# A change to a kernel

A Trainium2 kernel in raw Bass. Each change is traced through the code before it is run; then its result is given, and at the end why.

## The inputs

From the reference program:

~~~python
D_MODEL = 1024
BATCH = 1
SEQ = 256
DEPTH = 4
CHUNK = 64
N_MIXERS = 3
N_LAYERS_A = (DEPTH + 2) // 3
N_LAYERS_B = (DEPTH + 1) // 3
N_LAYERS_C = DEPTH // 3
RMS_EPS = 1e-6
N_MOD = 6
D_FF = -(-8 * D_MODEL // (3 * 256)) * 256
M_D_INNER = 2 * D_MODEL
M_HEAD_DIM = 64
M_HEADS = M_D_INNER // M_HEAD_DIM
M_GROUPS = 8
M_D_STATE = 128
M_D_CONV = 4
M_CONV_DIM = M_D_INNER + 2 * M_GROUPS * M_D_STATE
M_D_IN_PROJ = M_D_INNER + M_CONV_DIM + M_HEADS
R_HEAD_DIM = 64
R_HEADS = D_MODEL // R_HEAD_DIM
R_DECAY_LORA = max(32, int(round(1.8 * D_MODEL ** 0.5 / 32)) * 32)
R_AAA_LORA = max(32, int(round(1.8 * D_MODEL ** 0.5 / 32)) * 32)
R_GATE_LORA = max(32, int(round(0.6 * D_MODEL ** 0.8 / 32)) * 32)
R_GN_EPS = 64e-5
F_HEAD_DIM = 64
F_HEADS = D_MODEL // F_HEAD_DIM
Q_BLOCK = 128
kernel_name = 'hybrid_ssd_rwkv7_fox_adaln_trunk'
~~~

The reference program's inputs, by name, type and shape:

~~~text
x: float32 [1, 256, 1024]
c: float32 [1, 1024]
ada_w: float32 [4, 1024, 6144]
ada_b: float32 [4, 6144]
norm1_w: float32 [4, 1024]
norm2_w: float32 [4, 1024]
ffn_w1: float32 [4, 1024, 2816]
ffn_w3: float32 [4, 1024, 2816]
ffn_w2: float32 [4, 2816, 1024]
m_in_w: float32 [2, 1024, 6176]
m_conv_w: float32 [2, 4, 4096]
m_conv_b: float32 [2, 4096]
m_dt_bias: float32 [2, 32]
m_A_log: float32 [2, 32]
m_D: float32 [2, 32]
m_norm_w: float32 [2, 2048]
m_out_w: float32 [2, 2048, 1024]
r_mix: float32 [1, 6, 1024]
r_w_rkv: float32 [1, 3, 1024, 1024]
r_w0: float32 [1, 1024]
r_w1: float32 [1, 1024, 64]
r_w2: float32 [1, 64, 1024]
r_a0: float32 [1, 1024]
r_a1: float32 [1, 1024, 64]
r_a2: float32 [1, 64, 1024]
r_g1: float32 [1, 1024, 160]
r_g2: float32 [1, 160, 1024]
r_k_k: float32 [1, 1024]
r_k_a: float32 [1, 1024]
r_r_k: float32 [1, 16, 64]
r_lnx_w: float32 [1, 1024]
r_lnx_b: float32 [1, 1024]
r_out_w: float32 [1, 1024, 1024]
f_qkvf_w: float32 [1, 1024, 3088]
f_fgate_b: float32 [1, 16]
f_q_norm_w: float32 [1, 64]
f_k_norm_w: float32 [1, 64]
f_out_w: float32 [1, 1024, 1024]
~~~

## The kernel

This version passes the check below. Parts that the changes do not touch are left out, as marked.

~~~python
from contextlib import ExitStack
import math
import numpy as np
import concourse.bass as bass
from concourse import mybir
ALU = mybir.AluOpType
ACT = mybir.ActivationFunctionType
AX = mybir.AxisListType
F32 = mybir.dt.float32
F32R = mybir.dt.float32r
P = 128
D = 1024
S = 256
DEPTH = 4
KD = D // P
TT = S // P
NB = 512
DFF = 2816
KF = DFF // P
# ... lines 20 to 25 left out
R_H = 16
# ... lines 27 to 34 left out
SLOT = 2 * UNIT
RING = 3
# ... lines 37 to 46 stand in the diff
    COL[_n] = _at
    _at += _r
# ... lines 49 to 55 stand in the diff
def vector_parts():
    out = []
    for name, n in VECTORS:
        r = 0
        while r < n:
            at = COL[name] + r
# ... lines 62 to 65 left out
def trunk(nc, t, out):
    with ExitStack() as ctx:
        def sb(name, shape):
            return ctx.enter_context(nc.sbuf_tensor(name, shape, F32))
        def sem(name):
            return ctx.enter_context(nc.semaphore(name))
        base = -(-nc.sbuf_base // 32) * 32
        ARENA = 25600
# ... lines 74 to 76 left out
        def part(name, off, *shape):
# ... lines 78 to 80 left out
        gate = sb("gate", [P, 2, D])
        vcol = sb("vcol", [P, NVEC])
        mcol = sb("mcol", [P, 32])
        nsc = sb("nsc", [P, 2, KD])
        ident = sb("ident", [P, P])
        ones = sb("ones", [P, P])
        halves = sb("halves", [P, P])
        upto = sb("upto", [P, 384])
        after = sb("after", [P, P])
# ... lines 90 to 95 left out
        small = sb("small", [P, 8])
# ... lines 97 to 110 left out
        g_hi = part("g_hi", 2048, KF, S)
        g_lo = part("g_lo", 7680, KF, S)
        y_hi = part("y_hi", 4096, M_KT, S)
        y_lo = part("y_lo", 0, M_KT, S)
        o_hi = part("o_hi", 6144, KD, S)
        o_lo = part("o_lo", 14592, KD, S)
# ... lines 117 to 119 left out
        def carve(off, *dims):
            n = int(np.prod(dims))
            assert off + n <= ARENA, (off, n)
            v = arena[:, off:off + n]
            if len(dims) == 2:
                v = v.rearrange("p (a b) -> p a b", a=dims[0])
            elif len(dims) == 3:
                v = v.rearrange("p (a b c) -> p a b c", a=dims[0], b=dims[1])
            elif len(dims) == 4:
                v = v.rearrange("p (a b c d) -> p a b c d", a=dims[0], b=dims[1], c=dims[2])
            return v
# ... lines 131 to 137 stand in the diff
        scT = carve(12288, M_G, 384)
        dec = carve(15360, 3, 384)
# ... lines 140 to 155 left out
        def unsplit(name, off, *shape):
# ... lines 157 to 162 stand in the diff
        r_GH = carve(18432, NE, 2, CH)
        r_F2 = carve(22528, KD, HD)
# ... lines 165 to 174 left out
        act_full, act_free = sem("act_bank_full"), sem("act_bank_free")
        dve_full, dve_free = sem("dve_bank_full"), sem("dve_bank_free")
        aux_full, aux_free = sem("aux_bank_full"), sem("aux_bank_free")
        acc_full, acc_free = sem("acc_full"), sem("acc_free")
        act_step, dve_step, pool_step = sem("act_step"), sem("dve_step"), sem("pool_step")
        landed = [sem(f"slot_landed{i}") for i in range(RING)]
        ada_used, unit_used, raw_used = sem("ada_slot_used"), sem("unit_used"), sem("raw_slot_used")
        hi_ready, split_ready = sem("unit_hi_ready"), sem("unit_split_ready")
# ... lines 183 to 193 stand in the diff
        xbc_silu, seg_ready, a_ready, gmat_ready = sem("xbc_silu"), sem("seg_ready"), sem("log_decay_ready"), sem("gmat_ready")
        z_ready, yz_ready, sq_ready, rs_ready, yn_ready = (sem("z_ready"), sem("yz_ready"), sem("sq_ready"),
                                                          sem("rs_ready"), sem("yn_ready"))
        yn_done = sem("yn_done")
        f_sq, f_rs, f_qk = sem("fox_sq"), sem("fox_rs"), sem("fox_qk_ready")
        f_max, f_exp, f_norm = sem("fox_max"), sem("fox_exp"), sem("fox_norm")
        xs_ready = sem("rwkv_xs_ready")
        r_v2a, r_a2v = sem("rwkv_dve_to_act"), sem("rwkv_act_to_dve")
        r_v2p, r_a2p, ns_ready = sem("rwkv_dve_to_pe"), sem("rwkv_act_to_pe"), sem("rwkv_ns_ready")
        out_landed = sem("out_landed")
        block = ctx.enter_context(nc.Block())
        loads, key_of = [], {}
        def add(key, *parts):
            key_of[key] = len(loads)
            loads.append(parts)
        def slot(n):
            return ring[:, n % RING, :]
        def rows(w, n0, nn):
            return w[:, n0:n0 + nn].rearrange("(k p) n -> p k n", p=P)
        unit_of, n_units = {}, [0]
# ... lines 214 to 217 left out
        def load_ada(l, i):
            m, k = divmod(i, 4)
            add(("ada", l, i), (slice(0, SLOT), t["ada_w"][l][256 * k:256 * k + 256, m * D:(m + 1) * D].rearrange(
                "(k p) n -> p k n", p=P), P, D))
        def load_cols(how, key, w, n0):
# ... lines 223 to 239 stand in the diff
            if l % 3 == 0:
                o = l // 3
                for i in range(16):
# ... lines 243 to 254 stand in the diff
                    (slice(1024, 2048), t["r_w2"][0], (0, 64), 0),
                    (slice(1024, 2048), t["r_a2"][0], (64, 128), 0))
                add(("g1",), (slice(0, 1280), rows(t["r_g1"][0], 0, LORA_G), P, LORA_G))
# ... lines 258 to 263 stand in the diff
                    load_down(add, ("rout",), t["r_out_w"][0], i)
# ... lines 265 to 270 stand in the diff
        def unit_view(n, u):
# ... lines 272 to 277 stand in the diff
        arrive_at, total = [], [0] * RING
        for n, parts in enumerate(loads):
# ... lines 280 to 282 left out
        release = {}
# ... lines 284 to 290 left out
        def _(pe):
            jobs = {"act": 0, "dve": 0, "aux": 0}
            def open_bank(who):
                n = jobs[who]
                if n >= 2:
                    pe.wait_ge(act_free if who == "act" else dve_free, n - 1)
                return (psum_act if who == "act" else psum_dve)[n % 2]
            def close_bank(who, last):
                jobs[who] += 1
                last.then_inc(act_full if who == "act" else dve_full, 1)
                return jobs[who]
# ... lines 302 to 335 left out
            def mm(o, l, r, start=True, stop=True):
                return nc.tensor.matmul(o, l, r, start=start, stop=stop, skip_group_check=True)
# ... lines 338 to 357 left out
            def down(key, nk, lhs, ready=None, splits=True):
                d = count["down"]
                count["down"] += 1
                if d:
                    pe.wait_ge(acc_free, 4 * d)
                for k in range(nk):
                    if ready:
                        ready(k)
                    if splits:
                        w = next_unit()
                    elif k % 2 == 0:
                        n = arrive(pe, (*key, k // 2))
                    for tt in range(TT):
                        for nh in range(2):
                            o, ns = psum_acc[tt * 2 + nh][:, :], slice(nh * NB, (nh + 1) * NB)
                            if splits:
                                last = mm3(o, lhs(k, tt), (w[0][:, ns], w[1][:, ns]), k == 0, k == nk - 1)
                            else:
                                last = mm(o, lhs(k, tt), slot(n)[:, (k % 2) * D:(k % 2 + 1) * D][:, ns], k == 0, k == nk - 1)
                            if k == nk - 1:
                                last.then_inc(acc_full, 1)
                    if splits:
                        if k < nk - 1:
                            unit_read(last)
                        else:
                            unit_release.append((acc_full, 4 * d + 4))
                    elif k == nk - 1:
                        release[n] = (acc_full, 4 * d + 4)
                    elif k % 2:
                        count["raw"] += 1
                        last.then_inc(raw_used, 1)
                        release[n] = (raw_used, count["raw"])
# ... lines 390 to 410 left out
            def narrow(width):
                b = open_bank("dve")
                for tt in range(TT):
                    for k in range(KD):
# ... lines 415 to 436 stand in the diff
                for j in range(4):
# ... lines 438 to 452 left out
            def ffn(l):
                note(("ffn", l))
# ... lines 455 to 462 stand in the diff
                narrow(M_H)
# ... lines 464 to 481 left out
                for h in range(M_H + 4):
                    if h < M_H:
                        pe.wait_ge(seg_ready, (M_H + R_H) * o + h + 1)
# ... lines 485 to 498 left out
                def square_sums(g):
                    pe.wait_ge(sq_ready, M_G * o + g + 1)
                    b = open_bank("act")
                    mm(b[:, 0:256], ones[:, :], sqz[:, 2 * g, :], True, False)
                    close_bank("act", mm(b[:, 0:256], ones[:, :], sqz[:, 2 * g + 1, :], False, True))
# ... lines 504 to 509 stand in the diff
                    note(("zdone", o, i))
# ... lines 511 to 516 left out
            def fox():
# ... lines 518 to 529 left out
                for i in range(4):
                    b = open_bank("dve")
                    for u in range(2):
# ... lines 533 to 537 left out
                        if u == 0:
# ... lines 539 to 544 stand in the diff
                    if h < R_H:
# ... lines 546 to 562 left out
                    if h >= 4 and h % 2 == 0:
# ... lines 564 to 566 left out
                        for q in range(2):
                            hh, oo = 2 * p + q, slice(HD * q, HD * q + HD)
                            mm(b[oo, 0:256], fv[:, 0, hh * HD:(hh + 1) * HD], fpT[:, hh % 4, 0:256], True, False)
# ... lines 570 to 576 stand in the diff
                w1 = slot(n)[:, 0:512].rearrange("p (k c) -> p k c", k=KD)
                a1 = slot(n)[:, 512:1024].rearrange("p (k c) -> p k c", k=KD)
# ... lines 579 to 613 left out
                for i in range(4):
# ... lines 615 to 617 left out
                    for j in range(4):
                        pe.wait_ge(r_a2p, j + 1)
                        b = open_bank("act")
                        close_bank("act", mm(b[:, :], halves[:, :], arena[:, 4096 + NB * j:4096 + NB * (j + 1)]))
# ... lines 622 to 627 stand in the diff
                    b = open_bank("act")
# ... lines 629 to 661 left out
                def each(who, pair, lh, rh):
                    b, last = open_two(who), [None, None]
                    for turn in range(2):
                        for e in range(8):
                            for s in range(2):
                                pr = half(turn ^ s)
                                E = 8 * (2 * pair + s) + e
# ... lines 669 to 673 left out
                pe.wait_ge(acc_free, 4 * count["down"])
# ... lines 675 to 712 left out
                for pair in range(2):
                    read_out("dve", zj[pair])
                    for hf, who in enumerate(("act", "dve")):
                        b, last = open_two(who), [None, None]
                        for turn in range(2):
                            for e in range(4):
                                for s in range(2):
                                    pr = half(turn ^ s)
                                    E = 8 * (2 * pair + s) + 4 * hf + e
# ... lines 722 to 739 left out
                G, H = by_entry(r_GH[:, :, 0, :]), by_entry(r_GH[:, :, 1, :])
# ... lines 741 to 803 left out
            for v in range(NVT):
                r = min(P, NVEC - v * P)
# ... lines 806 to 830 stand in the diff
            counts = {}
            job = [0]
            def tell(ins, s=dve_step, hold=True):
                counts[s.name] = counts.get(s.name, 0) + 1
                ins.then_inc(s, 1)
                if hold:
                    dve.wait_ge(s, counts[s.name])
            def take():
                dve.wait_ge(dve_full, job[0] + 1)
                return psum_dve[job[0] % 2]
            def give(ins):
                job[0] += 1
                ins.then_inc(dve_free, 1)
                dve.wait_ge(dve_free, job[0])
# ... lines 845 to 848 left out
            def give_aux(ins):
                aux[0] += 1
                ins.then_inc(aux_free, 1)
# ... lines 852 to 854 left out
            def col(name, i, n=1):
                return vcol[:, COL[name] + i:COL[name] + i + n]
            def wide(name, i, n=KD):
                return col(name, i, n).unsqueeze(2).broadcast_to([P, n, S])
# ... lines 859 to 880 stand in the diff
                if not rwkv_done[0]:
                    until = min(until, before_rwkv)
                while at["load"] < len(loads):
                    n = at["load"]
                    if n in unit_of:
                        while at["unit"] < unit_of[n] + 2:
                            u = at["unit"]
                            if u >= until:
                                return
                            dve.wait_ge(hi_ready, u + 1)
                            raw = unit_view(n, u - unit_of[n])
                            o = w_lo[:, u % UNITS, :]
                            hi = w_hi[:, u % UNITS, :].bitcast(F32)
                            if len(raw.shape) == 3:
                                o, hi = (v.rearrange("p (k c) -> p k c", k=KD) for v in (o, hi))
                            tell(V.tensor_tensor(o, raw, hi, ALU.subtract), split_ready, hold=False)
# ... lines 897 to 925 stand in the diff
                norms[0] += 1
                splits = (l, which) != (1, 0)
# ... lines 928 to 930 left out
                for j in range(4):
                    if j % 2:
                        b = take()
                        for u in range(2):
                            k = 2 * j + u
                            ins = V.tensor_scalar(hT[:, k, :], b[:, u * S:(u + 1) * S], nsc[:, which, k:k + 1],
# ... lines 937 to 952 left out
            def residual(g):
                for tt in range(TT):
                    for nh in range(2):
                        b = psum_acc[2 * tt + nh]
                        dve.wait_ge(acc_full, 4 * res[0] + 2 * tt + nh + 1)
# ... lines 958 to 961 left out
            def ffn(l):
                f0 = first_unit("up", l, 0, 0)
                def low(i):
                    v = slice(2 * i, 2 * i + 2)
                    dve.wait_ge(g_hi_ready, KF // 2 * l + i + 1)
                    tell(V.tensor_tensor(flat(g_lo[:, v, :]), gx[:, i % 3, :], flat(g_hi[:, v, :]).bitcast(F32), ALU.subtract), g_split, hold=False)
                stream(f0 + UNITS)
                for i in range(KF // 2):
# ... lines 970 to 972 left out
                    give(V.tensor_tensor(gx[:, i % 3, :], gx[:, i % 3, :], b[:, :], ALU.mult))
# ... lines 974 to 979 stand in the diff
                f0 = first_unit("xbc", o, 0)
# ... lines 981 to 989 left out
                for j in range(16):
# ... lines 991 to 993 left out
                    for tap in range(1, 4):
                        sft = 3 - (3 - tap)
                        for u in range(2):
                            c = 2 * j + u
                            w = col("m_conv_w", o * 128 + (3 - tap) * 32 + c)
                            ins = V.scalar_tensor_tensor(out=xbcT[:, c, sft:S], in0=b[:, u * S:(u + 1) * S - sft], scalar=w,
# ... lines 1000 to 1008 left out
                for j in range(8):
                    b = take()
                    for tt in range(TT):
                        ins = V.tensor_tensor(xd[:, tt, 256 * j:256 * j + 256].rearrange("p (h d) -> p h d", h=4),
# ... lines 1013 to 1043 left out
                m0 = first_unit("mout", o, 0)
# ... lines 1045 to 1049 left out
                    gated(g)
                stream(m0 + UNITS)
# ... lines 1052 to 1057 stand in the diff
                dve.wait_ge(qkw_landed, 16 * 4)
                tell(V.tensor_scalar(qkw[:, 0:1], qkw[:, 0:1], HD ** -0.5, None, ALU.mult))
# ... lines 1060 to 1066 left out
                for i in range(8):
                    stream(f0 + 2 * i + 2 + UNITS)
                    dve.wait_ge(f_rs, i + 1)
                    m, j = i // 4, i % 4
# ... lines 1071 to 1079 stand in the diff
                    tell(V.reciprocal(fst[:, 3, :, h], fst[:, 2, :, h]))
                    for blk, r in enumerate((slice(0, P), slice(P, 384))):
                        tell(V.tensor_scalar(flg[:, h % 4, r], flg[:, h % 4, r], fst[:, 3, blk, h:h + 1], None, ALU.mult), f_norm if blk else dve_step)
                for h in range(R_H + 4):
                    if h < R_H:
# ... lines 1085 to 1087 left out
                        for blk, r in enumerate((slice(0, P), slice(P, 384))):
                            ins = V.tensor_tensor_reduce(flg[:, h % 4, r], b[:, r], neg[:, r], 1.0, -3e38, ALU.add, ALU.max,
                                                         fst[:, 0, blk, h:h + 1])
                            give(ins) if blk else tell(ins)
# ... lines 1092 to 1102 stand in the diff
                rs = r_hid[:, 2, :]
# ... lines 1104 to 1108 left out
                waits = [0, 0, m0 + 1, m0 + 2, 0, 0]
# ... lines 1110 to 1115 left out
                dve.wait_ge(act_free, m0 + 11)
# ... lines 1117 to 1119 left out
                for j in range(4):
                    b = take()
# ... lines 1122 to 1127 stand in the diff
                tell(V.tensor_tensor(flat(r_xsA), flat(r_xsA), flat(r_xsB), ALU.mult))
                tell(V.scalar_tensor_tensor(out=r_xsB[:, :, :], in0=r_a[:, :, :], scalar=-1.0, in1=wide("r_k_a", 0), op0=ALU.add, op1=ALU.mult))
# ... lines 1130 to 1135 left out
                tell(V.tensor_tensor(r_a[:, :, :], r_a[:, :, :], wide("r_r_k", 0), ALU.mult), r_v2p)
                tell(V.tensor_tensor(flat(r_k), flat(r_k), flat(r_xsB), ALU.mult))
# ... lines 1138 to 1143 stand in the diff
                    give(V.tensor_tensor(v, v, b[:, :], ALU.mult))
# ... lines 1145 to 1224 left out
                for j in range(4):
# ... lines 1226 to 1228 left out
                    for u in range(2):
                        k = 2 * j + u
                        tell(V.tensor_scalar(r_k[:, k, :], r_k[:, k, :], col("r_lnx_w", k), col("r_lnx_b", k), ALU.mult, ALU.add))
                    tell(V.tensor_tensor(v, v, flat(r_v[:, 2 * j:2 * j + 2, :]), ALU.add))
# ... lines 1233 to 1246 stand in the diff
                    rwkv()
# ... lines 1248 to 1260 stand in the diff
            counts = {}
            job = [0]
            def tell(ins, s=act_step):
                counts[s.name] = counts.get(s.name, 0) + 1
                ins.then_inc(s, 1)
                act.wait_ge(s, counts[s.name])
            def take():
                act.wait_ge(act_full, job[0] + 1)
                return psum_act[job[0] % 2]
            def give(ins):
                job[0] += 1
                ins.then_inc(act_free, 1)
                act.wait_ge(act_free, job[0])
            def flat(v):
                return v.rearrange("p a b -> p (a b)")
            def col(name, i):
                return vcol[:, COL[name] + i:COL[name] + i + 1]
            at = [0, 0]
            split_loads = sorted(unit_of)
            rwkv_done = [False]
            def stream(until):
                if not rwkv_done[0]:
                    until = min(until, before_rwkv)
                while at[0] < min(until, n_units[0]):
                    u = at[0]
                    n = split_loads[u // 2]
                    if u % 2 == 0:
                        act.wait_ge(landed[n % RING], arrive_at[n])
                    if u >= UNITS:
                        act.wait_ge(*unit_release[u - UNITS])
                    o = w_hi[:, u % UNITS, :]
                    raw = unit_view(n, u % 2)
                    if len(raw.shape) == 3:
                        o = o.rearrange("p (k c) -> p k c", k=KD)
                    tell(A(o, raw, ACT.Copy), hi_ready)
                    at[0] += 1
# ... lines 1297 to 1299 left out
            def norm(l, which):
                if norms[0] == 0:
                    act.wait_ge(x_landed, 16)
                for tt in range(TT):
                    for nh in range(2):
                        if norms[0]:
                            act.wait_ge(acc_free, 4 * norms[0] - 3 + 2 * tt + nh)
                        r = slice(nh * NB, (nh + 1) * NB)
                        tell(A(xn[:, tt, r], x[:, tt, r], ACT.Square, accum_out=small[:, nh:nh + 1]))
# ... lines 1309 to 1315 stand in the diff
                        k = 2 * j + u
                        ins = A(hT[:, k, :], b[:, u * S:(u + 1) * S], ACT.Identity, scale=nsc[:, which, k:k + 1],
# ... lines 1318 to 1322 left out
            def ffn(l):
                f0 = first_unit("up", l, 0, 0)
# ... lines 1325 to 1327 left out
                for i in range(KF // 2):
                    stream(f0 + 4 * i + UNITS)
                    b = take()
                    if i >= 3:
                        act.wait_ge(g_split, KF // 2 * l + i - 2)
# ... lines 1333 to 1343 left out
            def mamba(o):
                f0 = first_unit("xbc", o, 0)
# ... lines 1346 to 1419 left out
            def fox():
# ... lines 1421 to 1451 left out
                for h in range(R_H + 2):
# ... lines 1453 to 1459 left out
                    if h >= 2:
                        hh = h - 2
                        b = take()
                        if hh >= 4:
                            p = (hh - 4) // 2
                            act.wait_ge(dve_full, d0 + min(2 * p + 5, R_H) + p + 1)
                        give(A(fpT[:, hh % 4, :], b[:, 0:384], ACT.Copy))
                stream(first_unit("fout", 0) + KD + UNITS - 1)
            def rwkv():
# ... lines 1469 to 1514 left out
                for j in range(4):
                    b = take()
                    for q in range(2):
                        E = 16 * (j // 2) + 8 * q + 4 * (j % 2)
                        ins = A(r_KU[:, E:E + 4, 0, :].rearrange("p (k t) d -> p t k d", t=TT),
# ... lines 1520 to 1559 left out
            act.dma_start(rowb[:, 144:208], t["m_D"].rearrange("a h -> (a h)").partition_broadcast(P)).then_inc(d_landed, 16)
# ... lines 1561 to 1565 left out
            for v in range(NVT):
                b = take()
# ... lines 1568 to 1573 stand in the diff
                if l % 3 == 0:
# ... lines 1575 to 1583 left out
        def _(pool):
            G = nc.gpsimd
            n = [0]
            def done(ins):
                n[0] += 1
                ins.then_inc(pool_step, 1)
                pool.wait_ge(pool_step, n[0])
            def select(v, pattern, base, mult, fill=0.0, op=ALU.is_ge):
                done(G.affine_select(out=v, in_=v, compare_op=op, fill=fill, base=base, pattern=pattern, channel_multiplier=mult))
# ... lines 1593 to 1600 stand in the diff
            done(G.memset(halves[0:64, 0:64], 1.0))
# ... lines 1602 to 1628 left out
            G.memset(small[:, 6:7], 0.0).then_inc(consts, 1)
            pool.wait_ge(d_landed, 16)
# ... lines 1631 to 1644 stand in the diff
            for n, parts in enumerate(loads):
                if n == RING:
                    sp.dma_start(x[:, :, :], t["x"][0].rearrange("(t p) d -> p t d", p=P)).then_inc(x_landed, 16)
                if n >= RING:
                    sp.wait_ge(*release[n - RING])
# ... lines 1650 to 1655 left out
            sp.wait_ge(acc_free, 8 * DEPTH)
# ... lines 1657 to 1677 left out
~~~

## The check

Each version is built for the chip and then run in the instruction-level simulator with its race detector on. The run must end, and the outputs must be finite and agree with the reference within bounds. A version can fail by a data race, a semaphore race, a deadlock, NaN or inf, wrong values, a read of memory that it has not written, or a refusal by the build. The simulator fills memory that was never written with NaN and refuses most reads of bytes that still belong to an earlier tile.

## Change 1, to the kernel above

~~~diff
--- before.py
+++ after.py
@@ -37,10 +37,11 @@
 UNITS = 5
 NADA = 24
 EARLY = 4
+MIXER_REDUCED = {8: 2, 10: 3, 13: 4}
 NEG = -1e30
 VECTORS = [("c", KD), ("norm1_w", 4 * KD), ("norm2_w", 4 * KD), ("m_conv_w", 256), ("m_conv_b", 64),
            ("m_norm_w", 32), ("r_mix", 48), ("r_w0", 8), ("r_a0", 8), ("r_k_k", 8), ("r_k_a", 8),
-           ("r_r_k", 8), ("r_lnx_w", 8), ("r_lnx_b", 8)]
+           ("r_r_k", 8), ("r_lnx_w", 8), ("r_lnx_b", 8), ("ada_b", 192)]
 COL = {}
 _at = 0
 for _n, _r in VECTORS:
@@ -49,7 +50,7 @@
 NVEC = _at
 NVT = -(-NVEC // P)
 N_ROWS = 3
-VEC_LAYOUT = {"c": "a d -> (a d)", "norm1_w": "a d -> (a d)", "norm2_w": "a d -> (a d)", "m_conv_w": "a b d -> (a b d)",
+VEC_LAYOUT = {"c": "a d -> (a d)", "ada_b": "a d -> (a d)", "norm1_w": "a d -> (a d)", "norm2_w": "a d -> (a d)", "m_conv_w": "a b d -> (a b d)",
               "m_conv_b": "a d -> (a d)", "m_norm_w": "a d -> (a d)", "r_mix": "a b d -> (a b d)", "r_r_k": "a b d -> (a b d)"}
 for _n in ("r_w0", "r_a0", "r_k_k", "r_k_a", "r_lnx_w", "r_lnx_b"):
     VEC_LAYOUT[_n] = "a d -> (a d)"
@@ -131,7 +132,7 @@
         vrow = carve(8192, NVT, P)
         xn = carve(0, TT, D)
         gx = carve(13312, 3, NB)
-        ada = carve(ARENA - 6144, 6144)
+        ada = carve(ARENA - 4096, 4, D)
         xbcT = carve(0, 32, S)
         xd = carve(8192, TT, M_IN)
         sqz = carve(8192, M_KT, S)
@@ -157,6 +158,7 @@
             return nc.alloc_sbuf_tensor_at(name, [P, *shape], F32, offset=w_base + 4 * off)
         NE = 2 * R_H
         r_before, r_upto, r_P = (unsplit(nm, 2048 * i, NE, CH) for i, nm in enumerate(("r_before", "r_upto", "r_P")))
+        r_ada = unsplit("r_ada", 0, 2, D)
         r_KU = unsplit("r_KU", 6144, NE, 2, CH)
         r_Z = carve(16384, NE, CH)
         r_N, r_Ns, r_X = (carve(18432 + 2048 * i, NE, CH) for i in range(3))
@@ -183,11 +185,13 @@
         h_hi_ready, h_split, g_hi_ready, g_split = sem("h_hi_ready"), sem("h_split"), sem("g_hi_ready"), sem("g_split")
         ident_ready = sem("identity_ready")
         wn_split = sem("narrow_weight_split")
-        ada_zero, ada_bias = sem("ada_zeroed"), sem("ada_bias_landed")
+        gate_landed = [sem(f"gate_bias_landed{g}") for g in range(2)]
+        vcol_ready = sem("vectors_ready")
         consts, vec_landed, x_landed, row_landed = sem("consts"), sem("vectors_landed"), sem("x_landed"), sem("rows_landed")
         first_tap = sem("conv_first_tap")
         c_landed, qkw_landed, d_landed, dskip_ready = sem("c_landed"), sem("qk_norm_landed"), sem("d_skip_landed"), sem("d_skip_ready")
-        cond_ready, mod_ready = sem("cond_ready"), sem("mod_ready")
+        cond_ready = sem("cond_ready")
+        mod_ready = [sem(f"mod_ready{i}") for i in range(2)]
         x_ready, rstd_ready, xn_ready = sem("x_ready"), sem("rstd_ready"), sem("xn_ready")
         wdt_landed = sem("narrow_weight_landed")
         dt_e, decay_ready = sem("dt_e"), sem("decay_rates_ready")
@@ -223,17 +227,29 @@
             how(key, (slice(0, SLOT), rows(w, n0, 256), P, 256))
         def load_down(how, key, w, i):
             how((*key, i), (slice(0, SLOT), w[256 * i:256 * i + 256, :].rearrange("(k p) n -> p k n", p=P), P, D))
+        def ffn_parts(l):
+            parts = [(l, 5)] + ([(1, 3)] if l == 0 else [])
+            return parts + ([(l + 1, 0), (l + 1, 1)] if l + 1 < DEPTH else [])
+        def ffn_reduced(l):
+            parts = ffn_parts(l)
+            at_k = [2 + 2 * i for i in range(len(parts))]
+            if len(parts) > 1:
+                at_k[-1] = 19
+            return list(zip(at_k, parts))
         def load_ffn(l):
-            pending = list(range(NADA)) if l + 1 < DEPTH else []
+            parts = ffn_parts(l)
+            pending = [(pl, 4 * m + k) for pl, m in parts for k in range(4)]
+            n_up = len(pending) - (4 if len(parts) > 1 else 0)
+            spots = [1 + i * 20 // n_up for i in range(n_up)]
             for i in range(KF // 2):
                 for m, w in enumerate(("ffn_w1", "ffn_w3")):
                     load_cols(split, ("up", l, i, m), t[w][l], i * 256)
-                    if pending and i and not (m and i % 4 == 3):
-                        load_ada(l + 1, pending.pop(0))
+                    if 2 * i + m in spots:
+                        load_ada(*pending.pop(0))
             for i in range(KF // 2):
                 load_down(split, ("down2", l), t["ffn_w2"][l], i)
-                if pending:
-                    load_ada(l + 1, pending.pop(0))
+                if i % 2 and pending:
+                    load_ada(*pending.pop(0))
         for i in range(8):
             load_ada(0, i)
         for l in range(DEPTH):
@@ -243,12 +259,11 @@
                     load_cols(split, ("xbc", o, i), t["m_in_w"][o], M_IN + i * 256)
                 for i in range(8):
                     load_cols(split, ("z", o, i), t["m_in_w"][o], i * 256)
-                    if l == 0:
-                        load_ada(0, 8 + i)
+                    load_ada(l, 8 + i)
                 for i in range(8):
                     load_down(split, ("mout", o), t["m_out_w"][o], i)
-                    if l == 0:
-                        load_ada(0, 16 + i)
+                    if i < 4:
+                        load_ada(l, 16 + i)
             elif l % 3 == 1:
                 add(("lora",), (slice(0, 512), rows(t["r_w1"][0], 0, LORA), P, LORA),
                     (slice(512, 1024), rows(t["r_a1"][0], 0, LORA), P, LORA),
@@ -258,6 +273,8 @@
                 for j in (1, 0, 2):
                     for i in range(4):
                         load_cols(add, ("rkv", j, i), t["r_w_rkv"][0, j], i * 256)
+                        if j < 2:
+                            load_ada(1, 8 + i if j else 16 + i)
                 add(("g2",), (slice(0, 1024), t["r_g2"][0, 0:128], (0, 128), 0),
                     (slice(1024, 2048), t["r_g2"][0, 128:160], (0, 32), 0))
                 for i in range(4):
@@ -265,6 +282,10 @@
             else:
                 for i in range(12):
                     load_cols(split, ("qkv", i), t["f_qkvf_w"][0], i * 256)
+                    if i % 3 < 2:
+                        load_ada(2, 8 + i // 3 * 2 + i % 3)
+                for i in range(4):
+                    load_ada(2, 16 + i)
                 for i in range(4):
                     load_down(split, ("fout",), t["f_out_w"][0], i)
             load_ffn(l)
@@ -272,6 +293,14 @@
             if loads[n][0][3] == 256:
                 return slot(n).rearrange("p (k c) -> p k c", k=KD)[:, :, u * P:(u + 1) * P]
             return slot(n)[:, u * UNIT:(u + 1) * UNIT]
+        ada_order = [key[1:] for key in key_of if key[0] == "ada"]
+        ada_place = {key: i for i, key in enumerate(ada_order)}
+        assert all(ada_place[l, 4 * m + 3] == ada_place[l, 4 * m] + 3 for l in range(DEPTH) for m in range(6))
+        def part_sum(l, m):
+            if l == 1 and m in (2, 4):
+                return r_ada[:, m // 4, :]
+            where = {2: 0, 3: 1, 4: 2} if (l, m) != (1, 3) else {3: 1}
+            return ada[:, {0: 2, 1: 3, 5: 0, **where}[m], :]
         def first_unit(*key):
             return unit_of[key_of[key]]
         before_rwkv = first_unit("down2", 0, KF // 2 - 1) + 2
@@ -415,22 +444,18 @@
                         last = mm3(b[:, tt * width:(tt + 1) * width], h_parts(k, slice(tt * P, (tt + 1) * P)),
                                    (wn_hi[:, k, 0:width], wn_lo[:, k, 0:width]), k == 0, k == KD - 1)
                 close_bank("dve", last)
-            def columns(pieces):
-                b = open_bank("dve")
-                for j, m in enumerate(pieces):
-                    for k in range(KD):
-                        last = mm(b[:, j * KD + k:j * KD + k + 1], ada[:, m * D + k * P:m * D + (k + 1) * P], ones[:, 0:1])
-                close_bank("dve", last)
-            def modulation_a(l):
-                pe.wait_ge(ada_used, NADA * l + 8)
-                columns((0, 1))
-            def modulation_b(l):
-                pe.wait_ge(ada_used, NADA * (l + 1))
-                for m in (2, 5):
+            def reduce_part(l, m):
+                pe.wait_ge(ada_used, ada_place[l, 4 * m + 3] + 1)
+                v = part_sum(l, m)
+                if m in (2, 5):
                     for nh in range(2):
                         b = open_bank("dve")
-                        close_bank("dve", mm(b[:, :], ones[:, :], ada[:, m * D + nh * NB:m * D + (nh + 1) * NB]))
-                columns((3, 4))
+                        close_bank("dve", mm(b[:, :], ones[:, :], v[:, nh * NB:(nh + 1) * NB]))
+                    return
+                b = open_bank("dve")
+                for k in range(KD):
+                    last = mm(b[:, k:k + 1], v[:, k * P:(k + 1) * P], ones[:, 0:1])
+                close_bank("dve", last)
             norms = [0]
             def norm(l, which):
                 note(("norm", l, which))
@@ -455,8 +480,12 @@
                 for i in range(KF // 2):
                     two_tiles("act")
                     two_tiles("dve")
-                down(("down2", l), KF, lambda k, tt: (g_hi[:, k, tt * P:(tt + 1) * P], g_lo[:, k, tt * P:(tt + 1) * P]),
-                     lambda k: pe.wait_ge(g_split, KF // 2 * l + k // 2 + 1))
+                reduced = dict(ffn_reduced(l))
+                def ready(k):
+                    if k in reduced:
+                        reduce_part(*reduced[k])
+                    pe.wait_ge(g_split, KF // 2 * l + k // 2 + 1)
+                down(("down2", l), KF, lambda k, tt: (g_hi[:, k, tt * P:(tt + 1) * P], g_lo[:, k, tt * P:(tt + 1) * P]), ready)
             def mamba(o):
                 note(("mamba", o))
                 pe.wait_ge(wn_split, 1 if o == 0 else 3)
@@ -504,6 +533,8 @@
                 def normed(k):
                     if 1 <= k <= M_G - EARLY:
                         square_sums(EARLY + k - 1)
+                    if k in MIXER_REDUCED:
+                        reduce_part(3 * o, MIXER_REDUCED[k])
                     pe.wait_ge(yn_ready, M_G * o + k // 2 + 1)
                 for i in range(EARLY + 1):
                     two_tiles("act")
@@ -539,6 +570,8 @@
                             unit_read(last)
                     close_bank("dve", last)
                     bank_read("dve")
+                reduce_part(2, 2)
+                reduce_part(2, 3)
                 note("foxhead")
                 pe.wait_ge(f_qk, 8)
                 for h in range(R_H + 4):
@@ -570,7 +603,10 @@
                             last = mm(b[oo, P:256], fv[:, 1, hh * HD:(hh + 1) * HD], fpT[:, hh % 4, 256:384], False, True)
                         close_bank("dve", last)
                 all_read_out()
-                down(("fout",), KD, lambda k, tt: (o_hi[:, k, tt * P:(tt + 1) * P], o_lo[:, k, tt * P:(tt + 1) * P]))
+                def ready(k):
+                    if k == 4:
+                        reduce_part(2, 4)
+                down(("fout",), KD, lambda k, tt: (o_hi[:, k, tt * P:(tt + 1) * P], o_lo[:, k, tt * P:(tt + 1) * P]), ready)
             def rwkv():
                 note("rwkv")
                 n = arrive(pe, ("lora",))
@@ -622,6 +658,8 @@
                 pe.wait_ge(xs_ready, 6)
                 for i in range(4):
                     two_tiles_raw(("rkv", 2, i), "act", r_xsV)
+                    if i % 2:
+                        reduce_part(1, 2 if i == 1 else 4)
                 note("vt")
                 read_out("act", mark["vt"][0])
                 for j in range(4):
@@ -806,25 +844,18 @@
                 b = open_bank("act")
                 close_bank("act", tr(b[:, 0:r], vrow[0:r, v, :], r))
             pe.wait_ge(consts, 1)
-            modulation_a(0)
+            reduce_part(0, 0)
+            reduce_part(0, 1)
             for l in range(DEPTH):
-                if l == 1:
-                    modulation_b(l)
                 norm(l, 0)
-                if l > 1:
-                    modulation_b(l)
                 if l % 3 == 0:
                     mamba(l // 3)
                 elif l % 3 == 1:
                     rwkv()
                 else:
                     fox()
-                if l == 0:
-                    modulation_b(0)
                 norm(l, 1)
                 ffn(l)
-                if l + 1 < DEPTH:
-                    modulation_a(l + 1)
         @block.vector
         def _(dve):
             V = nc.vector
@@ -859,22 +890,24 @@
             def adaln(l, i):
                 n = arrive(dve, ("ada", l, i))
                 m, k4 = divmod(i, 4)
-                if i == 0 or i == 8:
-                    dve.wait_ge(ada_bias, 16 * (l + 1))
+                v = part_sum(l, m)
                 for k in range(2):
                     for hf in range(2):
                         if (k, hf) == (0, 1) and counts.get("ada_slot_used"):
                             dve.wait_ge(ada_used, counts["ada_slot_used"])
-                        o = ada[:, m * D + hf * NB:m * D + (hf + 1) * NB]
-                        ins = V.scalar_tensor_tensor(out=o, in0=slot(n)[:, k * D + hf * NB:k * D + (hf + 1) * NB],
-                                                     scalar=col("c", 2 * k4 + k), in1=o, op0=ALU.mult, op1=ALU.add)
+                        o = v[:, hf * NB:(hf + 1) * NB]
+                        raw, scale = slot(n)[:, k * D + hf * NB:k * D + (hf + 1) * NB], col("c", 2 * k4 + k)
+                        if k4 == 0 and k == 0:
+                            ins = V.tensor_scalar(o, raw, scale, None, ALU.mult)
+                        else:
+                            ins = V.scalar_tensor_tensor(out=o, in0=raw, scalar=scale, in1=o, op0=ALU.mult, op1=ALU.add)
                         if k == 1 and hf == 1:
                             tell(ins, ada_used, hold=False)
                         else:
                             counts["dve_step"] = counts.get("dve_step", 0) + 1
                             ins.then_inc(dve_step, 1)
                             dve.wait_ge(dve_step, counts["dve_step"] - (1 - k if hf == 0 else 1))
-                release[n] = (ada_used, NADA * l + i + 1)
+                release[n] = (ada_used, ada_place[l, i] + 1)
             at = {"load": 0, "unit": 0}
             keys = list(key_of)
             def stream(until):
@@ -897,29 +930,39 @@
                             at["unit"] += 1
                         release[n] = (split_ready, unit_of[n] + 2)
                     elif keys[n][0] == "ada":
-                        if u_next(n) > until:
+                        if u_next(n) >= until:
                             return
                         adaln(*keys[n][1:])
+                    elif not rwkv_done[0]:
+                        return
                     at["load"] += 1
+            def next_part():
+                while at["load"] not in unit_of and keys[at["load"]][0] != "ada":
+                    at["load"] += 1
+                assert keys[at["load"]][0] == "ada", keys[at["load"]]
+                adaln(*keys[at["load"]][1:])
+                at["load"] += 1
             def u_next(n):
                 while n < len(loads) and n not in unit_of:
                     n += 1
                 return unit_of[n] if n in unit_of else n_units[0]
             rwkv_done = [False]
-            def modulation_a(l):
-                b = take()
-                give(V.tensor_copy(mcol[:, 0:16], b[:, 0:16]))
-                tell(V.scalar_tensor_tensor(out=nsc[:, 0, :], in0=mcol[:, 8:16], scalar=1.0,
-                                            in1=col("norm1_w", l * KD, KD), op0=ALU.add, op1=ALU.mult), mod_ready)
-            def modulation_b(l):
-                for g in range(2):
+            def reduced_part(l, m):
+                if m in (2, 5):
+                    g = m // 5
+                    dve.wait_ge(gate_landed[g], 16 * (l + 1))
                     for nh in range(2):
                         b = take()
-                        give(V.tensor_scalar(gate[:, g, nh * NB:(nh + 1) * NB], b[:, :], 1.0, None, ALU.add))
+                        v = gate[:, g, nh * NB:(nh + 1) * NB]
+                        give(V.scalar_tensor_tensor(out=v, in0=b[:, :], scalar=1.0, in1=v, op0=ALU.add, op1=ALU.add))
+                    return
+                which, scale = divmod(m, 3)
+                v = mcol[:, 16 * which + 8 * scale:16 * which + 8 * scale + 8]
                 b = take()
-                give(V.tensor_copy(mcol[:, 16:32], b[:, 0:16]))
-                tell(V.scalar_tensor_tensor(out=nsc[:, 1, :], in0=mcol[:, 24:32], scalar=1.0,
-                                            in1=col("norm2_w", l * KD, KD), op0=ALU.add, op1=ALU.mult), mod_ready)
+                give(V.tensor_tensor(v, b[:, 0:KD], col("ada_b", 48 * l + 8 * m, KD), ALU.add))
+                if scale:
+                    tell(V.scalar_tensor_tensor(out=nsc[:, which, :], in0=v, scalar=1.0, in1=col(("norm1_w", "norm2_w")[which], l * KD, KD),
+                                                op0=ALU.add, op1=ALU.mult), mod_ready[which])
             norms = [0]
             split_norms = [0]
             def norm(l, which):
@@ -974,6 +1017,9 @@
                     if i:
                         low(i - 1)
                 low(KF // 2 - 1)
+                for k, part in ffn_reduced(l):
+                    stream(first_unit("down2", l, 0) + k + UNITS)
+                    reduced_part(*part)
                 stream(first_unit("down2", l, 0) + KF + UNITS - 1)
                 residual(1)
             def mamba(o):
@@ -1052,6 +1098,9 @@
                 for g in range(EARLY, M_G):
                     normed(g)
                     stream(m0 + UNITS + g - EARLY)
+                for k, m in MIXER_REDUCED.items():
+                    stream(m0 + k + UNITS)
+                    reduced_part(3 * o, m)
                 stream(m0 + M_KT + UNITS - 1)
             def fox():
                 f0 = first_unit("qkv", 0)
@@ -1071,9 +1120,11 @@
                     v = flat(fqk[:, m, 2 * j:2 * j + 2, :])
                     tell(V.scalar_tensor_tensor(out=v, in0=v, scalar=qkw[:, m:m + 1], in1=frs[:, i % 2, :], op0=ALU.mult, op1=ALU.mult), f_qk)
                 for i in range(4):
-                    stream(f0 + 16 + 2 * i + UNITS)
+                    stream(min(f0 + 16 + 2 * i + UNITS, f0 + 24))
                     b = take()
                     give(V.tensor_copy(fv[:, :, 256 * i:256 * i + 256], b[:, :].rearrange("p (t d) -> p t d", t=TT)))
+                reduced_part(2, 2)
+                reduced_part(2, 3)
                 a0 = mark["foxhead"][0]
                 def normalise(h):
                     dve.wait_ge(f_exp, h + 1)
@@ -1092,11 +1143,15 @@
                         tell(V.tensor_scalar(fst[:, 1, :, h], fst[:, 0, :, h], -1.0, None, ALU.mult), f_max)
                     if 1 <= h < R_H + 1:
                         normalise(h - 1)
+                    if h < R_H and h % 4 == 3:
+                        next_part()
                     if h >= 4 and h % 2 == 0:
                         b = take()
                         p = (h - 4) // 2
                         tell(V.tensor_copy(o_hi[:, p, :], b[:, 0:256]))
                         give(V.tensor_tensor(o_lo[:, p, :], b[:, 0:256], o_hi[:, p, :].bitcast(F32), ALU.subtract))
+                stream(first_unit("fout", 0) + 4 + UNITS)
+                reduced_part(2, 4)
                 stream(first_unit("fout", 0) + KD + UNITS - 1)
             def rwkv():
                 m0 = mark["rwkv"][0]
@@ -1122,6 +1177,9 @@
                     v = slice(2 * j, 2 * j + 2)
                     give(V.tensor_copy(flat(r_k[:, v, :]), b[:, :]))
                     tell(V.tensor_tensor(r_xsA[:, v, :], r_k[:, v, :], wide("r_k_k", 2 * j, 2), ALU.mult), r_v2a)
+                    next_part()
+                for j in range(4):
+                    next_part()
                 dve.wait_ge(r_a2v, 5)
                 tell(V.tensor_scalar(flat(r_xsB), flat(r_xsB), 1e-12, None, ALU.max))
                 tell(V.reciprocal(flat(r_xsB), flat(r_xsB)))
@@ -1138,6 +1196,8 @@
                 dve.wait_ge(r_a2v, 7)
                 tell(V.tensor_copy(pend[:, :, :], r_dx[:, :, CH - 1:S:CH]))
                 tell(V.tensor_tensor(flat(r_r), flat(r_r), flat(r_dx), ALU.mult), r_v2p)
+                reduced_part(1, 2)
+                reduced_part(1, 4)
                 for j in range(4):
                     b = take()
                     v = flat(r_v[:, 2 * j:2 * j + 2, :])
@@ -1233,14 +1293,13 @@
                     b = take()
                     give(V.tensor_tensor(v, v, b[:, :], ALU.mult))
             dve.wait_ge(cond_ready, 1)
-            stream(0)
-            modulation_a(0)
+            for i in range(8):
+                next_part()
+            dve.wait_ge(vcol_ready, 1)
+            reduced_part(0, 0)
+            reduced_part(0, 1)
             for l in range(DEPTH):
-                if l == 1:
-                    modulation_b(l)
                 norm(l, 0)
-                if l > 1:
-                    modulation_b(l)
                 if l % 3 == 0:
                     mamba(l // 3)
                 elif l % 3 == 1:
@@ -1248,13 +1307,9 @@
                     rwkv_done[0] = True
                 else:
                     fox()
-                if l == 0:
-                    modulation_b(0)
                 residual(0)
                 norm(l, 1)
                 ffn(l)
-                if l + 1 < DEPTH:
-                    modulation_a(l + 1)
         @block.scalar
         def _(act):
             A = nc.scalar.activation
@@ -1309,7 +1364,7 @@
                     tell(A(small[:, 2:3], small[:, 0:1], ACT.Identity, bias=small[:, 1:2]))
                     tell(A(small[:, 3:4], small[:, 2:3], ACT.Ln, scale=1.0 / D, bias=epsc[:, 0:1]))
                     tell(A(small[:, 4 + tt:5 + tt], small[:, 3:4], ACT.Exp, scale=-0.5), rstd_ready)
-                act.wait_ge(mod_ready, 2 * l + 1 + which)
+                act.wait_ge(mod_ready[which], l + 1)
                 for j in (0, 2):
                     b = take()
                     for u in range(2):
@@ -1568,6 +1623,7 @@
                 r = min(P, NVEC - v * P)
                 r0 = 0 if v else KD
                 give(A(vcol[:, v * P + r0:v * P + r], b[:, r0:r], ACT.Copy))
+            tell(A(small[:, 7:8], vcol[:, 0:1], ACT.Copy), vcol_ready)
             act.wait_ge(consts, 1)
             for l in range(DEPTH):
                 norm(l, 0)
@@ -1593,8 +1649,9 @@
             done(G.memset(ident[:, :], 0.0))
             G.affine_select(out=ident[:, :], in_=ident[:, :], compare_op=ALU.not_equal, fill=1.0, base=0,
                             pattern=[[-1, P]], channel_multiplier=1).then_inc(ident_ready, 1)
-            done(G.memset(ada[:, :], 0.0))
-            pool.dma_start(ada[0:1, :], t["ada_b"][0:1, :]).then_inc(ada_bias, 16)
+            def gate_bias(l, g):
+                m = 5 if g else 2
+                pool.dma_start(gate[:, g, :], t["ada_b"][l, m * D:(m + 1) * D].partition_broadcast(P)).then_inc(gate_landed[g], 16)
             pool.dma_start(wnar[:, :, :], t["m_in_w"][0][:, M_IN + M_XBC:].rearrange("(k p) n -> p k n", p=P)).then_inc(wdt_landed, 16)
             done(G.memset(ones[:, :], 1.0))
             done(G.memset(halves[:, :], 0.0))
@@ -1631,14 +1688,17 @@
             skips = rowb[:, 144:208].rearrange("p (a c two) -> p a c two", a=2, two=2)
             done(G.tensor_copy(dskip[0:64, :, :], skips[0:64, :, :, 0]))
             G.tensor_copy(dskip[64:128, :, :], skips[64:128, :, :, 1]).then_inc(dskip_ready, 1)
+            gate_bias(0, 0)
+            gate_bias(0, 1)
             for l in range(1, DEPTH):
                 pool.wait_ge(acc_free, 8 * l - 4)
                 if l == 1:
                     pool.dma_start(wnar[:, :, 0:R_H], t["f_qkvf_w"][0][:, 3 * D:].rearrange("(k p) n -> p k n", p=P)).then_inc(wdt_landed, 16)
                 if l == 3:
                     pool.dma_start(wnar[:, :, :], t["m_in_w"][1][:, M_IN + M_XBC:].rearrange("(k p) n -> p k n", p=P)).then_inc(wdt_landed, 16)
-                done(G.memset(ada[:, :], 0.0))
-                pool.dma_start(ada[0:1, :], t["ada_b"][l:l + 1, :]).then_inc(ada_bias, 16)
+                gate_bias(l, 0)
+                pool.wait_ge(acc_free, 8 * l)
+                gate_bias(l, 1)
         @block.sync
         def _(sp):
             sp.dma_start(vrow[0:KD, 0, :], t["c"].rearrange("a d -> (a d)").rearrange("(r p) -> r p", p=P)).then_inc(c_landed, 16)
~~~

### Trace

1. The hunks, in order.
- `MIXER_REDUCED`; `ada_b` joins `VECTORS`, so `vcol` grows by 192 columns.
- `ada` shrinks to four rows at arena 21504..25600; `r_ada` is new at `w_base + 0`.
- New semaphores `gate_landed[2]`, `vcol_ready`, `mod_ready[2]`; `ada_zero`, `ada_bias` go.
- `ffn_parts`, `ffn_reduced` and the load lists spread the ada loads; `ada_place`, `part_sum` index them.
- PE: `reduce_part` replaces the modulations, inside `down`, mamba, fox, rwkv.
- DVE: `adaln` overwrites on its first term; `stream` stops earlier; `next_part`, `reduced_part`.
- ACT: waits `mod_ready[which]`, signals `vcol_ready`.
- Pool: `gate_bias` DMAs into `gate`.

2. Sizes. NVEC goes 536 to 728, NVT 5 to 6; `vcol` gains 768 bytes per partition. `vrow` covers 8192..8960, clear of `ada`. Semaphores: net +2. The SBUF total cannot be formed.

3. Load order. Layer 0: `ffn_parts` = (0,5),(1,3),(1,0),(1,1); n_up 12, spots 1,2,4,6,7,9,11,12,14,16,17,19, distinct; four more after down loads i=1,3,5,7. Layers 1, 2: n_up 8, spots 1,3,6,8,11,13,16,18. Layer 3: spots 1,6,11,16. Every part's four loads are consecutive in `ada_order`, so the assert holds; fox gives indices 8..15 from i=0,1,3,4,6,7,9,10.

4. Are rows of `ada` rewritten before the PE reads them? Layer 0: parts 2,3 in rows 0,1 during z; part 4 in row 2 during mout; reduced at k=8,10,13. Part (0,5) takes row 0, (1,3) row 1, (1,0) row 2, all loaded in ffn up, after DVE has taken the banks of the earlier reductions in `reduced_part`. (1,1) goes to row 3, last read at start. `take()` waits `dve_full`, which the reading matmul increments, so these overwrites are ordered.

5. Does `adaln` order its first write? k4=0,k=0 uses `tensor_scalar`, later terms accumulate. Steps: (0,0) waits count-1, (0,1) waits count-1 which covers (0,0), (1,0) waits its own count which covers (0,1). Across loads `dve.wait_ge(ada_used, counts[...])` sits before (0,1); half 0 was already waited. Release values `ada_place+1` equal the increment order, since DVE walks loads in list order.

6. Deadlock in mamba down? (0,4) loads follow mout 0..3. DVE's `stream(m0+UNITS+g-EARLY)` ends at m0+8. The last ada has `u_next` = m0+8, and `>= until` returns; it runs in `stream(m0+8+UNITS)`, whose units up to m0+12 need `unit_release` of m0+7, read before PE stops at k=8. PE at k=8 needs only (0,2), long done. k=10 needs units to m0+14 against release m0+9; k=13 likewise. In ffn, at_k = 2,4,6,19; the last (l+1,1) load follows down i=7, `u_next` = d0+16 < d0+19+5. No cycle. Two-bank parts: `open_bank` for the second waits only for the job before the part's first bank, which DVE has already given.

7. Fox. Ada (2,8..15) are interleaved with qkv; the last has `u_next` = f0+22. The last V stream is min(f0+27, f0+24) = f0+24, which covers it; the first (2,16) has `u_next` = f0+24 and returns. `next_part` at h=3,7,11,15 takes the four. Part 4 writes row 2, last read for (2,0), taken in ffn(1). ACT's `d0` comes from `mark["foxhead"]`, noted after the two new reductions. PE order, V banks then (2,2),(2,3), matches DVE.

8. Gate bias. `gate_bias(l,0)` follows `acc_free >= 8l-4`, the mixer residual of layer l-1, last reader of `gate[:,0]`. `gate_bias(l,1)` follows `8l`, the ffn residual. One DMA per semaphore is in flight: the next needs a residual that follows `dve.wait_ge(gate_landed[g], 16*(l+1))`. The sum b + 1 + bias equals the old value; `give` waits for completion. One PSUM input, one SBUF input, both at partition 0: legal.

9. `mod_ready[which]` counts one per scale part. which=0: (0,1) at start, (l+1,1) in ffn(l); which=1: (l,4). ACT waits l+1. The shift part precedes the scale part each time: (1,3) in ffn(0), then (1,4). Is `mcol[:,16:24]` overwritten in ffn(0) while ACT's norm(0,1) reads it? DVE took ffn banks whose matmuls need the h parts; that chain passes through `h_split`, whose lines are left out. `vcol_ready` follows the `give` of each `vcol` copy, so `ada_b` columns are written before the first read.

10. Rwkv stream stop. `elif not rwkv_done[0]: return` halts at `lora`. `next_part` skips lora, g1, rkv(1,0), runs (1,8), and so on: four in the j loop, four after, eight ada loads. Ring of 3: load rkv(0,1) needs release of ada(1,16)'s predecessor chain, load n waits release[n-3]. Sequence: rkv(1,3), a11, rkv(0,0), a16, rkv(0,1), a17, rkv(0,2), a18, rkv(0,3), a19, rkv(2,0). The four trailing `next_part` need rkv(0,0)..(0,2) consumed by PE: a17 waits rkv(0,0), a19 waits rkv(0,2). PE's r projection needs an `xs_ready` count from DVE; its place lies in the left-out lines, with the k banks taken after the mix steps. The `halves` matmuls wait `r_a2p`, fed by `r_v2a` told before each `next_part`. If PE ran `halves` before r, still no DVE step after the `next_part` calls is visible as a need. In the j loop, a8 waits g1's release, a9 waits rkv(1,0), already read. rkv(2,0) waits a18. No printed cycle.

11. `r_ada` aliases `w_hi` units 0,1 (floats 0..2048), and `r_before`. Who last touched those bytes? ACT's `w_hi` writes and PE's reads in ffn(0) down; DVE waited `acc_full` in `residual(1)`, covering every matmul, which in turn followed the splits. ACT streams no unit past `before_rwkv` until rwkv ends. The first `r_ada` access is the overwrite of step 5, in both rows, so nothing is read under that name unwritten. Then `r_before`: PE reads `r_ada` in `reduce_part(1,2)` and `(1,4)`. The printed DVE lines before `reduced_part(1,2)` write `r_xs*`, `r_k`, `r_a`, `pend`, `r_r`, none at `w_base`. After `reduced_part(1,4)` DVE has taken both banks. The writers of `r_before` are left out; they read PE jobs issued after the `vt` note, later than both reductions, by PE program order, in which the Trainium skill (TensorE: Matmul & The Clock Gate) says matmuls complete.

12. (1,3) stays in row 1, offsets 22528..23552, overlapping `r_F2`; it is reduced in ffn(0) at k=4, before rwkv begins. (1,5) loads come after rwkv. Row 0 at 21504 lies inside the old `ada` range, which fox and mamba already avoided only between layers: earlier, layer 0's parts 2..5 were summed during mamba at 21504..25600, the same bytes. For fox, modulation_b formerly finished before fox, now rows 0..2 are live during it; the fox carves are left out, except `o_hi` ending at 8192 and `o_lo` ending at 16640.

13. DVE bank order in rwkv: PE emits (1,2),(1,4) among "act" v tiles; DVE takes them before the `r_v` loop, consistent with the printed order.

14. Weighing. No printed line gives a fault. The riskiest new access is the write and PE read of `r_ada` over the `w_hi` bytes, closed by `dve.wait_ge(acc_full, ...)` in `residual` before and `take()` in `reduced_part(1, 4)` after. Remaining exposure is in unprinted fox carves and rwkv counts. The forecast is a pass.

Verdict before the run: it passes the check (chance of passing: 62 in 100).

### Result

The version deadlocked.

~~~text
DeadlockException: Deadlock detected!
simulate(): machine quiescent with 10 timeline(s) still parked — deadlock:
  Core 0: ACT waits for SP, SP waits for DVE, DVE waits for PE, PE waits for ACT.
  Core 0: ACT is stuck at I-19916 (EventSemaphore, just before kernel.py:1350): slot_landed2 (Sem113) is 1088 and must be >= 1104. SP I-22153 (DMACopy, kernel.py:1715) would add 16, but comes 1 instruction after I-22151, where SP is stuck; 43 more instructions would add to it.
  Core 0: SP is stuck at I-22151 (DMACopy, kernel.py:1715): ada_slot_used (Sem114) is 64 and must be >= 65. DVE I-16054 (TensorScalarPtr, kernel.py:903) would add 1, but comes 40 instructions after I-15998, where DVE is stuck; 31 more instructions would add to it.
  Core 0: DVE is stuck at I-15998 (CustomDveAnt, kernel.py:1140): dve_bank_full (Sem102) is 171 and must be >= 172. PE I-8240 (Matmult, kernel.py:366) would add 1, but comes 5 instructions after I-8235, where PE is stuck; 111 more instructions would add to it.
  Core 0: PE is stuck at I-8235 (EventSemaphore, just before kernel.py:366): seg_ready (Sem147) is 32 and must be >= 33. ACT I-19934 (Activation, kernel.py:1503) would add 1, but come
~~~

## Trying a fix

ACT waits in its `stream` for `slot_landed2` to reach 1104. SP's next load would add that, but SP stands on `ada_slot_used` >= 65. Counting `ada_order`: 20 loads for layer 0, 16 in ffn 0, 8 in rwkv, 12 in ffn 1 and (2,8) to (2,15) give 64, so 65 is (2,16). The load behind its release is (2,19), and the next is ("fout", 0). DVE would process (2,16) at `h % 4 == 3`, but waits at head 0 for bank 172. PE owes that bank and waits for `seg_ready` 33, ACT's first fox head; the message is cut there. The change put these four loads before fout and their `next_part` calls inside the heads. With UNITS = 5, ACT may run ahead into ("fout", 2), whose slot needs (2,19). All four must therefore precede head 0, after the V banks and `reduced_part(2, 3)`.

~~~diff
--- before.py
+++ after.py
@@ -1126,4 +1126,6 @@
                 reduced_part(2, 2)
                 reduced_part(2, 3)
+                for i in range(4):
+                    next_part()
                 a0 = mark["foxhead"][0]
                 def normalise(h):
@@ -1144,6 +1146,4 @@
                     if 1 <= h < R_H + 1:
                         normalise(h - 1)
-                    if h < R_H and h % 4 == 3:
-                        next_part()
                     if h >= 4 and h % 2 == 0:
                         b = take()
~~~

The four parts need only `f0 + 24` units split, which the capped V stream supplies, and their own ring releases; none needs a head. ACT then finds the fout slots landed. Counts and space stay the same, and mamba keeps an order that already ran for layer 0. The new risk is row 2 of `ada` being written before head 3, over fox carves left out. Layers 2 and 3 may also hide a later fault, but a pass is likelier. Chance of passing: 77 in 100.

The patched version passed the check.

The run confirms that taking the four parts before head 0 removes the deadlock; the patched version was not run on a chip. The four parts are no longer spread over the heads. "All four must therefore precede head 0" is not shown: it rests on ACT's reach in left-out lines, and ("fout", 1) needs only (2,18). Loading some `fout` loads ahead of the four, with DVE's splits to match, may be another way.

## Why change 1 failed

The rule comes from the code: `sp.wait_ge(*release[n - RING])` holds each load until the load three places earlier is released, so no engine may need a load that is held by a release which itself waits, directly or through other engines, for that engine's later progress. In the passing kernel `fout` followed `qkv` directly, released by splits made before the heads.

A chip would hang too (not run): the Trainium skill (Debugging Trainium Hangs) names unsatisfiable semaphore waits as a cause.

The trace in hindsight. Step 7 went wrong: "the first (2,16) has `u_next` = f0+24 and returns. `next_part` at h=3,7,11,15 takes the four." It followed DVE only and assumed no engine needed a load behind those four before h = 3. For ACT it checked only `d0`.

ACT's calls to `stream` in fox before the heads are left out, but part of their reach could be inferred. The removed line `stream(f0 + 16 + 2 * i + UNITS)` peaked at f0+27 and DVE's `stream` waits `hi_ready`, so ACT already copied `fout` units, up to f0+26, before DVE entered the heads. No hunk touches ACT's fox, and its printed `stream` waits `landed[n % RING]` with no stop at ada loads. Running `release[n - RING]` over (2,16)..(2,19) and `fout` 0, as step 10 did for rwkv, would have shown that `fout` 0 cannot be issued before h = 7.

Step 2 miscounts: NVEC goes 528 to 720; NVT 5 to 6 stands. Step 10 slips without effect on this fault: a8 sits three places after `lora`, so it waits for the release of `lora`, not of g1. Step 14's "No printed line gives a fault" is false, since the printed load order and `sp.wait_ge(*release[n - RING])` hold `fout` 0 behind the release of (2,17), which the printed `next_part` calls put inside the heads.

To carry over. When loads are inserted into an in-order ring and consumed late, run `release[n - RING]` over the loads that follow and check every engine that prefetches from the ring. A cap added to one engine's look-ahead calls for checking the other engine's reach at the same place.
